# A change to a kernel

A Trainium2 kernel in raw Bass. Each change is traced through the code before it is run; then its result is given, and at the end why.

## The inputs

From the reference program:

~~~python
D_MODEL = 1024
BATCH = 1
SEQ = 256
DEPTH = 1
MIX_WIDTH = D_MODEL
FNET_WIDTH = MIX_WIDTH // 2
FNET_GROUPS = 4
FNET_GROUP_DIM = FNET_WIDTH // FNET_GROUPS
HEAD_DIM = 64
N_Q_HEADS = (MIX_WIDTH - FNET_WIDTH) // HEAD_DIM
N_KV_HEADS = 2
GQA_GROUP = N_Q_HEADS // N_KV_HEADS
ATTN_WIDTH = N_Q_HEADS * HEAD_DIM
KV_WIDTH = N_KV_HEADS * HEAD_DIM
IN_WIDTH = FNET_WIDTH + ATTN_WIDTH + 2 * KV_WIDTH
D_FF = 2752
GRID_W = 64
AXIS_DIM = HEAD_DIM // 2
ROPE_THETA = 10000.0
Q_BLOCK = 128
EPS = 1e-6
DEPTH_2 = 2
N_A = DEPTH_2 // 2
N_B = DEPTH_2 - N_A
CONV_W = 3
N_HEADS = 8
HEAD_DIM_2 = D_MODEL // N_HEADS
BLOCK = 256
TOPK = 3
Q_CHUNK = 32
ROT_DIM = HEAD_DIM_2 // 4
ROPE_THETA_2 = 500000.0
MEM_LEN = 256
MEM_HEADS = 4
MEM_HEAD_DIM = D_MODEL // MEM_HEADS
D_FF_2 = ((8 * D_MODEL + 3 * 256 - 1) // (3 * 256)) * 256
_drawn_inputs = setup_inputs
def setup_inputs(seed=0):
    out = dict(first_inputs(seed))
    for name, value in second_inputs(seed + 1).items():
        if name != "x":
            out[name + "_2"] = value
    return out
def setup_inputs(seed=0):
    import zlib
    import numpy as np
    out = dict(_drawn_inputs(seed))
    spreads = {}
    factors = {'fnet_b': 2.73,
     'q_norm': 8.0,
     'k_norm': 8.0,
     'norm_mem_2': 8.0,
     'norm_memkv_2': 8.0,
     'norm_ffn_2': 3.566,
     'norm_final_2': 2.799,
     'kv_norm_2': 8.0}
    for name, (base, spread) in spreads.items():
        noise = np.random.default_rng([zlib.crc32(name.encode()), seed]).standard_normal(out[name].shape)
        drawn = base * np.exp(spread * noise) if base else spread * noise
        out[name] = __import__('jax').numpy.asarray(drawn.astype(out[name].dtype))
    for name, factor in factors.items():
        out[name] = (out[name] * factor).astype(out[name].dtype)
    return out
~~~

## The kernel

This version passes the check below. Parts that the changes do not touch are left out, as marked.

~~~python
from contextlib import ExitStack
import numpy as np
import concourse.bass as bass
from concourse import mybir
F32 = mybir.dt.float32
F32R = mybir.dt.float32r
I32 = mybir.dt.int32
ALU = mybir.AluOpType
ACT = mybir.ActivationFunctionType
AX = mybir.AxisListType
P = 128
S = 256
D = 1024
KB = D // P
KP = KB // 2
NT = S // P
TILE = 16
RING = 3
FF = 22
WARM = 12
LAST = 2752 % P
EPS = 1e-6
GQ_DIM, MEM_DIM, MOBA_DIM = 64, 256, 128
GQ_HEADS = 10
# ... lines 25 to 39 left out
FIRST, COUNT = {}, {}
_t = 0
for _name, _n in STREAM:
    FIRST[_name], COUNT[_name] = _t, _n
# ... lines 44 to 59 left out
PAIR, OUT, EMPTIED, REST, RESTS, TAKEN = {}, {}, {}, {}, [], {}
# ... lines 61 to 64 left out
        PAIR[_name, _j] = _p
# ... lines 66 to 111 left out
SUMS = ["x0", "mem", "mix", "ffn2", "mix0", "mem0", "ffn0", "mix1", "mem1", "ffn1", "final"]
SUM = {n: i for i, n in enumerate(SUMS)}
FOLDED = [n for n in SUMS if n not in ("mix0", "final")]
FOLD = {n: i for i, n in enumerate(FOLDED)}
# ... lines 116 to 133 left out
def program(nc, weights, x_t, mem_t, vectors, consts, fourier, fnet_w, positions, out_t):
    ctx = ExitStack()
    with ctx:
        def sb(name, shape, dt=F32):
            return ctx.enter_context(nc.sbuf_tensor(name, shape, dt))
        def sem(name):
            return ctx.enter_context(nc.semaphore(name))
        raw = [sb(f"raw{i}", [P, TILE, P]) for i in range(RING)]
        wt = [sb(f"wt{i}", [P, 2, TILE, P], F32R) for i in range(RING)]
        x = sb("x", [P, KB, S])
        work = sb("work", [P, KB, S])
# ... lines 145 to 147 left out
        q_t = sb("q_t", [P, KB, S])
# ... lines 149 to 152 left out
        ones = sb("ones", [P, P])
# ... lines 154 to 166 left out
        root = sb("root", [P, 3, 2 * GQ_HEADS])
        table_s = sb("table_s", [P, NT])
        col_x = sb("col_x", [P, NT])
# ... lines 170 to 183 left out
        bank = ctx.enter_context(nc.psum_tensor("bank", [P, 8, 2 * S], F32))
        acc = [bank[:, 4 + i, :].rearrange("p (a s) -> p a s", a=2) for i in range(4)]
# ... lines 186 to 189 left out
        def v(name, i=0):
            if name == "gain2":
                return gain2[:, i:i + 1]
            a = VCOL[name][0] + i
            return vec[:, a:a + 1]
# ... lines 195 to 197 left out
        def both(t, n=2, rows=P):
# ... lines 199 to 203 left out
        landed = [sem(f"weights_landed{i}") for i in range(RING)]
        start_landed = [sem(f"start_landed{i}") for i in range(KP + 2 * (RING - 1))]
        start_hi, start_lo = sem("start_hi"), sem("start_lo")
        x_landed = [sem(f"x_landed{b}") for b in range(KP)]
        vec_landed, mem_landed, const_landed = sem("vec_landed"), sem("mem_landed"), sem("const_landed")
        fourier_landed = sem("fourier_landed")
        ones_set, pads_set = sem("ones_set"), sem("pads_set")
        weight_hi, weight_lo = sem("weight_hi"), sem("weight_lo")
        tile_done = sem("tile_done")
        taken, rest_copied, drained, copied_out = sem("taken"), sem("rest_copied"), sem("drained"), sem("copied_out")
        acc_done = sem("acc_done")
        gated, whole, h_rounded, h_split = sem("gated"), sem("whole"), sem("h_rounded"), sem("h_split")
        added, six_added = sem("added"), sem("six_added")
        rounded, split_done = sem("rounded"), sem("split_done")
        squared, folded, summed = sem("squared"), sem("folded"), sem("summed")
        factor, spread, spread_taken = sem("factor"), sem("spread"), sem("spread_taken")
        linked = sem("linked")
        trig_ready, trig_done = sem("trig_ready"), sem("trig_done")
        qk_squared, qk_sum, qk_root, qk_spread, qk_normed, qk_done = (
            sem(n) for n in ("qk_squared", "qk_sum", "qk_root", "qk_spread", "qk_normed", "qk_done"))
        v_turned, v_copied = sem("v_turned"), sem("v_copied")
        f_feat, f_feat_copied, f_seq, f_seq_copied, f_out, f_rounded, f_split = (
            sem(n) for n in ("f_feat", "f_feat_copied", "f_seq", "f_seq_copied", "f_out", "f_rounded", "f_split"))
        a_scores, a_max, a_exp, a_probs, a_turned, a_turned_copied, a_out, a_rounded, a_split = (
            sem(n) for n in ("a_scores", "a_max", "a_exp", "a_probs", "a_turned", "a_turned_copied", "a_out",
                             "a_rounded", "a_split"))
        z_whole, tap_begun, tap_whole, tap_scaled = (sem(n) for n in ("z_whole", "tap_begun", "tap_whole", "tap_scaled"))
        y_whole, y_rounded, y_split = sem("y_whole"), sem("y_rounded"), sem("y_split")
        x_scaled = sem("x_scaled")
        head_turned = sem("head_turned")
        out_gained, out_ready, stored = sem("out_gained"), sem("out_ready"), sem("stored")
        EMPTIES = {"added": added, "drained": drained, "copied_out": copied_out, "taken": taken}
# ... lines 236 to 265 left out
        def _(sp):
# ... lines 267 to 274 left out
            def tiles(t0, t1):
                for t in range(t0, t1):
                    sp.wait_ge(weight_lo, t - RING + 1)
                    sp.dma_start(raw[t % RING][:], weights[t]).then_inc(landed[t % RING], 16)
            def down_tiles(n):
                t0 = FIRST[f"down{n}"]
                for i in range(FF // 2):
                    slot = (t0 + i) % RING
                    sp.wait_ge(weight_lo, t0 + i - RING + 1)
# ... lines 284 to 306 left out
            for b in range(KP):
                sp.wait_ge(out_ready, b + 1)
                sp.dma_start(out_t[:, pair(b), :], work[:, pair(b), :]).then_inc(stored, 16)
            sp.wait_ge(stored, 16 * KP)
        @block.gpsimd
        def _(pool):
            pool.memset(ones[:], 1.0).then_inc(ones_set, 1)
            pool.memset(weigh[:, :, 0:1], 1.0).then_inc(ones_set, 1)
            pool.memset(z_s[:, :, 0:2], 0.0).then_inc(pads_set, 1)
            def conv():
                pool.wait_ge(spread_taken, SUM["mix0"] + 1)
# ... lines 318 to 326 left out
        def _(pe):
            def with_hi(out, hi, a, first):
                return pe.matmul(out, hi, a.rearrange("p a s -> p (a s)"), start=first, stop=False, skip_group_check=True)
            def with_rest(out, lo, a, last):
                return pe.matmul(out[:, S:2 * S], lo, a[:, 0, :], start=False, stop=last, skip_group_check=True)
            def square_tile(t, out, a, ready=None, beside={}, in_parts=False, ks=(0, KB), ms=2, cuts=(), narrow=False):
                w = wt[t % RING]
                for k0, k1 in zip((ks[0], *cuts), (*cuts, ks[1])):
                    if k0 == 0 and not in_parts:
                        pe.wait_ge(weight_hi, t + 1)
                    for k in range(k0, k1):
# ... lines 338 to 342 left out
                        for m in range(ms):
                            if narrow:
                                for i in range(2):
                                    pe.matmul(out[:, m, 0:S], w[:, 0, m * KB + k, :], a[:, k, i, :], start=k == i == 0, stop=False,
                                              skip_group_check=True)
# ... lines 348 to 351 left out
                    for k in range(k0, k1):
                        for m in range(ms):
                            home = out[:, m, 0:S] if narrow else out[:, m, S:2 * S]
                            mm = pe.matmul(home, w[:, 1, m * KB + k, :], a[:, k, 0, :], start=False, stop=k == KB - 1,
                                           skip_group_check=True)
                if ks[1] == KB:
                    mm.then_inc(tile_done, 1)
            def narrow_values(t, out, a, w, beside, ks):
# ... lines 360 to 371 left out
                for k in range(*ks):
                    for n in range(NT):
                        mm = pe.matmul(o[n], a[:, k, 0, tok[n]], w[:, 1, :, k, :], start=False, stop=k == KB - 1, skip_group_check=True)
                if ks[1] == KB:
                    mm.then_inc(tile_done, 1)
            def value_tile(t, out, a, beside={}, ks=(0, KB), narrow=False):
# ... lines 378 to 390 left out
                for k in range(*ks):
                    for n in range(NT):
                        mm = pe.matmul(o[n][:, 1], a[:, k, 1, tok[n]], w[:, 0, :, k, :], start=False, stop=k == KB - 1,
                                       skip_group_check=True)
                if ks[1] == KB:
                    mm.then_inc(tile_done, 1)
# ... lines 397 to 401 left out
                    pe.wait_ge(EMPTIES[by], count)
            def banks_for(name, j, fresh=True):
                if fresh:
                    emptied(name, j)
                return pair_banks(name, j)
            def sums(name, ks=None):
                pe.wait_ge(ones_set, 2)
                if SUM[name]:
                    pe.wait_ge(spread_taken, SUM[name])
                cols = 2 if name == "mix0" else 1
                at = acc[0] if name == "final" else stat
                blocks = [0] if name in FOLD else list(range(KB))
                if name in FOLD:
                    pe.wait_ge(folded, FOLD[name] + 1)
                for k in blocks[slice(*ks) if ks else slice(None)]:
                    if name not in FOLD and k % 2 == 0:
                        pe.wait_ge(squared, KP * SUM[name] + k // 2 + 1)
                    if name == "final" and k == KB - 1:
                        pe.wait_ge(squared, KP * SUM[name] + KP + 1)
                    for n in range(NT):
                        mm = pe.matmul(at[:, 0, cols * n:cols * (n + 1)], work[:, k, n * P:(n + 1) * P],
                                       weigh[:, k, 0:cols], start=k == 0 and n == 0, stop=k == blocks[-1], skip_group_check=True)
                if not ks or ks[1] == len(blocks):
                    mm.then_inc(summed, 1)
            def spread_diagonal(count, half, at=stat):
                pe.wait_ge(factor, count)
                for t in range(NT):
                    mm = pe.matmul(at[:, half, t * P:(t + 1) * P], ones[:], diag[:, t, :], start=True, stop=True)
                mm.then_inc(spread, 1)
            def spread_factor(name):
                spread_diagonal(DIAG[name], 1, acc[0] if name == "final" else stat)
            def norm(name, start=False):
                if start:
                    return {1: {7: lambda: sums(name)}, 2: {5: lambda: spread_factor(name)}}
                if name not in DIAG:
                    return {1: {1: lambda: sums(name)}}
                return {1: {1: lambda: sums(name)}, 2: {3: lambda: spread_factor(name)}}
            def gate_up(n, name):
                phase = f"gu{n}"
                t0 = FIRST[phase]
                for j in range(FF):
                    ready = operand(name) if j == 0 else None
                    in_parts = n == 0 and j < RING
                    if in_parts and j == 0:
                        ready = lambda k: operand(name)(k) + (
# ... lines 447 to 449 left out
                    square_tile(t0 + j, banks_for(phase, j), xn, ready=ready, in_parts=in_parts,
                                beside=norm(name, n == 0).get(j, {}), ms=1 if j == FF - 1 and n < 2 else 2,
                                cuts=((2, 4, 6) if j == 0 else (4,)) if in_parts else (6,) if j == 0 else ())
            def down(n_ffn, norm_name, beside={}):
                name = f"down{n_ffn}"
                t0 = FIRST[name]
                def run(i, half0, d, ks, ms):
                    w = wt[(t0 + i) % RING]
                    blocks = [(8 * half0 + 4 * n + m, k, m, bank[:, 2 * PAIR[name, 2 * d + m // 2] + m % 2, :],
                               slice(0, LAST if k == FF - 1 and n_ffn < 2 else P))
                              for n, k in enumerate(ks) for m in ms]
                    for at, k, m, out, r in blocks:
                        with_hi(out, w[r, 0, at, :], h[r, k], k == 0)
                    if ks[0] % 4 == 2 * d and ms[0] == 0:
                        pe.wait_ge(weight_lo, t0 + i + 1)
                    for at, k, m, out, r in blocks:
                        mm = with_rest(out, w[r, 1, at, :], h[r, k], k == FF - 1)
                        if k == FF - 1 and (d, m) in ((0, 1), (0, 3), (1, 1), (1, 2)):
                            mm.then_inc(acc_done, 1)
                    return mm
                def pass_begins(d):
                    if d:
                        pe.wait_ge(spread_taken, SUM[norm_name] + 1)
                    emptied(name, 2 * d)
                    emptied(name, 2 * d + 1)
                for i in range(FF // 2):
                    if i in beside:
                        beside[i]()
                    pe.wait_ge(weight_hi, t0 + i + 1)
                    if i == 0:
                        pass_begins(0)
                    if i <= FF // 4:
                        pe.wait_ge(h_split, FF * n_ffn + min(4 * i + 4, FF))
                    if i < FF // 4:
                        mm = run(i, 0, 0, range(4 * i, 4 * i + 4), range(4))
                    elif i == FF // 4:
                        run(i, 0, 0, (FF - 2, FF - 1), range(4))
                        pass_begins(1)
                        mm = run(i, 1, 1, (0, 1), range(4))
                    elif i < FF // 2 - 1:
                        mm = run(i, 0, 1, range(4 * i - FF, 4 * i - FF + 4), range(4))
                    else:
                        for m in range(4):
                            mm = run(i, 0, 1, range(FF - 4, FF), (m,))
                    mm.then_inc(tile_done, 1)
            def residual(name, ready, b0=0, b1=KP, ks=None):
                for b in range(b0, b1):
                    k0, k1 = ks or (BEGUN.get(name, {}).get(b, 0), KB)
                    square_tile(FIRST[name] + b, banks_for(name, b, k0 == 0), h, ready=ready if b < 2 else None, ks=(k0, k1),
                                cuts=(6,) if b == 0 and k0 < 6 < k1 else ())
            def part(kind, j, ks=(0, KB), **more):
                what = PARTS[kind][j][0]
                t, out = FIRST[kind] + j, banks_for(kind, j, ks[0] == 0)
                if kind == "moba":
# ... lines 504 to 506 left out
                if what == "v":
                    value_tile(t, out, src, ks=ks, beside=more.get("beside", {}), narrow=kind in NARROW)
                else:
                    square_tile(t, out, src, ks=ks, narrow=kind in NARROW, **more)
# ... lines 511 to 516 left out
            def grouped_attention(ready):
                halves = [slice(i * GQ_DIM, (i + 1) * GQ_DIM) for i in range(2)]
                def scores(p):
# ... lines 520 to 522 left out
                    for t in range(NT):
                        for i, rows in enumerate(halves):
                            mm = pe.matmul(acc[i][:, t, :], q_t[rows, p, t * P:(t + 1) * P], gk_t[rows, :], start=True, stop=True)
                    mm.then_inc(a_scores, 2)
                def turn(u):
# ... lines 528 to 530 left out
                    for t in range(NT):
                        for kt in range(NT):
                            mm = pe.transpose(acc[2][:, kt, t * P:(t + 1) * P], probs[u % 2][:, t, kt * P:(kt + 1) * P], c("ident"))
                    mm.then_inc(a_turned, 1)
                scores(0)
                for p in range(4):
# ... lines 537 to 548 left out
                    for kt in range(NT):
                        for i, rows in enumerate(halves):
                            mm = pe.matmul(acc[3][rows, 0, :], v_s[:, kt, rows], probs_t[i][:, kt, :],
                                           start=kt == 0, stop=kt == NT - 1, skip_group_check=True)
                    mm.then_inc(a_out, 2)
                pieces("gqa", 3, 3, ready)
                residual(OUTPUT["gqa"], ready)
            def attention(kind, ready):
                u0, units = UNIT0[kind], plan(kind)
                def scores(n):
# ... lines 559 to 564 left out
                    for t in range(NT):
                        keys = (t + 1) * P if a["causal"] else S
                        for i in range(len(a["q"])):
                            mm = pe.matmul(acc[u % 2][:, t, 0:keys], a["q"][i][:, t * P:(t + 1) * P],
                                           a["k"][i][:, 0:keys], start=i == 0, stop=i == len(a["q"]) - 1)
                    mm.then_inc(a_scores, 1)
# ... lines 571 to 575 left out
                for n, a in enumerate(units):
# ... lines 577 to 580 left out
                    for t in range(NT):
                        for kt in range(t + 1 if a["causal"] else NT):
                            mm = pe.transpose(acc[2][:, kt, t * P:(t + 1) * P], probs[u % 2][:, t, kt * P:(kt + 1) * P],
                                              c("ident"))
                    mm.then_inc(a_turned, 1)
# ... lines 586 to 591 left out
                    for i, val in enumerate(a["v"]):
                        for kt in range(NT):
                            q0 = kt * P if a["causal"] else 0
                            mm = pe.matmul(acc[3][:, i, q0:S], val[:, kt, :], probs_t[u % 2][:, kt, q0:S],
                                           start=kt == 0, stop=kt == NT - 1, skip_group_check=True)
                    mm.then_inc(a_out, 1)
# ... lines 598 to 606 left out
            def head_sums():
                pe.wait_ge(qk_squared, 3)
                for t in range(NT):
                    for b in range(GQ_HEADS // 2):
                        at = GQ_HEADS * t + 2 * b
                        mm = pe.matmul(stat[:, 0, at:at + 2], qk_sq[b][:, t * P:(t + 1) * P], c("head_ones"),
                                       start=True, stop=True)
                mm.then_inc(qk_sum, 1)
            def head_factors():
                pe.wait_ge(qk_root, 1)
                for i in range(GQ_HEADS):
                    b, rows = i // 2, slice(i % 2 * GQ_DIM, (i % 2 + 1) * GQ_DIM)
                    for t in range(NT):
                        at = GQ_HEADS * t + i
                        mm = pe.matmul(acc[(b + 1) // 2][rows, (b + 1) % 2, t * P:(t + 1) * P],
                                       root[:, 1, at:at + 1].to_broadcast([P, GQ_DIM]), c("ident"), start=True, stop=True)
                    if i in (1, 5, 9):
                        mm.then_inc(qk_spread, 1)
            def feature_sums(g):
# ... lines 626 to 628 left out
                for n in range(NT):
                    mm = pe.matmul(feat[:, n, :], work[:, g, n * P:(n + 1) * P], dft_feature, start=True, stop=True)
                mm.then_inc(f_feat, 1)
# ... lines 632 to 636 left out
            for n in range(NT):
                mm = pe.transpose(acc[3][:, 0, n * P:(n + 1) * P], gv_t[:, n * P:(n + 1) * P], c("ident"))
            mm.then_inc(v_turned, 1)
            part("gqa", 0, ks=(0, 2))
            for g in range(4):
# ... lines 642 to 645 left out
                for n in range(NT):
                    pe.matmul(seq[:, 0, :], f_s[:, n, 0:P], dft_cos[:, n, :], start=n == 0, stop=False)
                    mm = pe.matmul(seq[:, 0, :], f_s[:, n, P:2 * P], dft_sin[:, n, :], start=False, stop=n == NT - 1)
                mm.then_inc(f_seq, 1)
# ... lines 650 to 657 left out
                pe.matmul(acc[3][:, 1, :], f_w[:, g, :], probs_t[g % 2][:, 0, :], start=True, stop=True).then_inc(f_out, 1)
# ... lines 659 to 666 left out
            for ks in ((0, 6), (6, KB)):
                for b in range(2):
                    residual("conv_out", lambda k: [(y_split, k // 2 + 1)], b, b + 1, ks)
# ... lines 670 to 674 left out
                    part(kind, j, **(dict(ready=operand(kind)) if j == first else {}), beside=norm(kind).get(j - first, {}))
                attention(kind, lambda k: [(a_split, UNIT0[kind] + k // 2 + 1)])
            memory_attention(0)
            gate_up(2, "ffn0")
            down(2, "ffn0")
            for j in range(AHEAD["moba"]):
                part("moba", j, **({0: dict(ready=operand("kv")), 3: dict(ready=operand("mix1"))}.get(j, {})),
                     beside=norm("mix1").get(j, {}))
            attention("moba", lambda k: [(a_split, UNIT0["moba"] + k + 1)])
            memory_attention(1)
            gate_up(3, "ffn1")
            down(3, "ffn1", {FF // 2 - 1: lambda: sums("final", (0, 4))})
            sums("final", (4, KB))
            spread_factor("final")
        @block.scalar
        def _(act):
            act.dma_start(vec[:], vectors).then_inc(vec_landed, 16)
            act.wait_ge(ones_set, 2)
            act.activation(small[:, 0, 0, :], ones[:, 0:NT], ACT.Copy)
            def split(t):
                if t >= TILES:
                    return
                act.wait_ge(landed[t % RING], landings(t))
                act.wait_ge(tile_done, t - RING + 1)
                act.activation(wt[t % RING][:, 0], raw[t % RING][:], ACT.Copy).then_inc(weight_hi, 1)
            def after(t):
                split(t + RING)
            def rest(name, j, col=None, factors=0):
                i, src = REST[name, j], pair_banks(name, j)[:, :, S:2 * S]
                act.wait_ge(tile_done, FIRST[name] + j + 1)
                if i >= 3:
                    out_of(act, *RESTS[i - 3])
                if col is None:
                    act.activation(rest_s[i % 3][:], src, ACT.Copy).then_inc(rest_copied, 1)
                else:
                    act.wait_ge(factor, factors)
# ... lines 711 to 713 left out
            def rest_part(kind, j):
                what, i = PARTS[kind][j]
                if kind == "moba":
                    src = pair_banks(kind, j)
                    if what == "q":
                        act.wait_ge(tile_done, FIRST[kind] + j + 1)
                        act.activation(q_t[:, pair(i), :], src[:, :, 0:S], ACT.Copy).then_inc(copied_out, 1)
                    elif what == "v":
                        act.wait_ge(tile_done, FIRST[kind] + j + 1)
# ... lines 723 to 734 left out
            def square_pair(b, src):
                act.activation(work[:, pair(b), :], src[:, pair(b), :], ACT.Square).then_inc(squared, 1)
            def stream_pair(b, write, gain, name):
                act.wait_ge(added, KP * ADD[write] + b + 1)
                if gain:
                    round_pair(b, x, gain, xn)
                if b == 0:
                    act.wait_ge(summed, SUM[name])
# ... lines 743 to 748 left out
            def gate_up(n):
                phase = f"gu{n}"
                t0 = FIRST[phase]
                for j in range(FF):
# ... lines 753 to 764 left out
                    act.wait_ge(whole, FF * n + j + 1)
                    act.activation(h[0:rows, j, 0, :], gate, ACT.Copy).then_inc(h_rounded, 1)
                    if n == 0 and 3 <= j < 3 + KP:
                        if j == 3:
                            act.wait_ge(mem_landed, 16)
                            act.wait_ge(summed, SUM["mem"])
                        square_pair(j - 3, mem)
            def down(n, gain, name, at_3=None):
                write = f"down{n}"
                t0 = FIRST[write]
                for i in range(FF // 2 - 2):
                    after(t0 + i)
                    if i == 2 and at_3:
                        at_3()
                    if i in (6, 7):
                        stream_pair(i - 6, write, gain, name)
                after(t0 + FF // 2 - 2)
                stream_pair(2, write, gain, name)
                if gain:
                    stream_pair(3, write, gain, name)
                    after(t0 + FF // 2 - 1)
                    return
                for k, told, count in ((KB - 2, six_added, 1), (KB - 1, added, KP * ADD[write] + KP)):
                    act.wait_ge(told, count)
                    act.activation(work[:, k, :], x[:, k, :], ACT.Square).then_inc(squared, 1)
            def exponential_table():
                act.activation(table_s[:], ones[:, 0:NT], ACT.Exp)
            def grouped_attention():
# ... lines 793 to 800 left out
                def turned(u):
# ... lines 802 to 804 left out
                    act.activation(probs_t[u % 2], acc[2], ACT.Copy).then_inc(a_turned_copied, 1)
# ... lines 806 to 823 left out
            def attention(kind):
# ... lines 825 to 845 left out
                for n, a in enumerate(units):
# ... lines 847 to 851 left out
                    if a["causal"]:
                        act.activation(probs_t[u % 2][:, 0, :], acc[2][:, 0, :], ACT.Copy)
                        act.activation(probs_t[u % 2][:, 1, P:S], acc[2][:, 1, P:S], ACT.Copy).then_inc(a_turned_copied, 1)
                    else:
                        act.activation(probs_t[u % 2], acc[2], ACT.Copy).then_inc(a_turned_copied, 1)
# ... lines 857 to 864 left out
                    act.activation(h[a["rows"], b0:b1, 0, :], acc[3][a["rows"], 0:b1 - b0, :], ACT.Copy).then_inc(a_rounded, 1)
                later(len(units) - 1)
            def start(i, tile, k0, k1, whole_tile):
                act.wait_ge(start_landed[i], 16)
                act.activation(rows_of(wt[tile][:, 0], k0, k1), rows_of(raw[tile][:], k0, k1),
                               ACT.Copy).then_inc(weight_hi if whole_tile else start_hi, 1)
# ... lines 871 to 894 left out
            def features_copied(g):
# ... lines 896 to 898 left out
                act.activation(probs[g % 2], feat, ACT.Copy).then_inc(f_feat_copied, 1)
# ... lines 900 to 902 left out
            act.activation(v_s[:, :, 0:P], acc[3][:, 0, :].rearrange("p (t d) -> p t d", t=NT), ACT.Copy).then_inc(v_copied, 1)
            for g in range(4):
# ... lines 905 to 907 left out
                act.activation(probs_t[g % 2][:, 0, :], seq[:, 0, :], ACT.Copy).then_inc(f_seq_copied, 1)
# ... lines 909 to 911 left out
                act.activation(h[:, g, 0, :], acc[3][:, 1, :], ACT.Identity, bias=v("fnet_b", g)).then_inc(f_rounded, 1)
# ... lines 913 to 924 left out
            for p in range(KP):
                for m in range(2):
# ... lines 927 to 932 left out
                    act.activation(tap_s[:, m, :], z_s[:, m, 2:S + 2], ACT.Copy, scale=v("conv_w", 2 * KB + k)).then_inc(tap_begun, 1)
# ... lines 934 to 936 left out
                act.activation(h[:, pair(p), 0, :], tap_s, ACT.Copy).then_inc(y_rounded, 1)
# ... lines 938 to 953 left out
            down(2, "kv_norm", "mix1", second_memory_operand)
# ... lines 955 to 960 left out
                rest_part("moba", j)
                if j < AHEAD["moba"] - 1:
                    after(FIRST["moba"] + j)
            attention("moba")
            stream("moba_o", "norm_mem1", "mem1")
            after(FIRST["mem1"] - 1)
            ahead("mem1")
            attention("mem1")
            stream("mem_o1", "norm_ffn1", "ffn1")
            after(FIRST["gu3"] - 1)
            gate_up(3)
            down(3, None, "final")
            for k in range(KB):
                e = act.activation(q_t[:, k, :], x[:, k, :], ACT.Copy, scale=v("norm_final", k))
            e.then_inc(out_gained, 1)
        @block.vector
        def _(dve):
            links = [0]
            def link(e):
                links[0] += 1
                e.then_inc(linked, 1)
                dve.wait_ge(linked, links[0])
            def split(t):
# ... lines 984 to 986 left out
                dve.tensor_tensor(wt[t % RING][:, 1], raw[t % RING][:], wt[t % RING][:, 0].bitcast(F32),
                                  ALU.subtract).then_inc(weight_lo, 1)
            def after(t):
                split(t + RING - 1)
            def rest_pair(name, b, src, gain, dst):
                dve.wait_ge(rounded, KP * OPERAND[name] + b + 1)
                for k in range(2 * b, 2 * b + 2):
                    e = dve.scalar_tensor_tensor(dst[:, k, 1, :], src[:, k, :], v(gain, k), dst[:, k, 0, :].bitcast(F32),
                                                 ALU.mult, ALU.subtract)
                e.then_inc(split_done, 1)
            def add(out, home, scale):
                link(dve.scalar_tensor_tensor(home, out[:, :, S:2 * S], scale, home, ALU.mult, ALU.add))
                return dve.scalar_tensor_tensor(home, out[:, :, 0:S], scale, home, ALU.mult, ALU.add)
            def add_pair(write, b, scale):
                if write in DOWNS:
                    dve.wait_ge(acc_done, KP * DOWNS[write] + b + 1)
                else:
                    dve.wait_ge(tile_done, FIRST[write] + b + 1)
                add(pair_banks(write, b), x[:, pair(b), :], scale).then_inc(added, 1)
            def add_final_banks(write, scale, told=None):
                out = pair_banks(write, KP - 1)
                dve.wait_ge(acc_done, KP * DOWNS[write] + KP)
                e = add(out[:, 0:1], x[:, KB - 2:KB - 1, :], scale)
                if told:
                    e.then_inc(told, 1)
                dve.wait_ge(tile_done, FIRST[write] + FF // 2)
                add(out[:, 1:2], x[:, KB - 1:KB, :], scale).then_inc(added, 1)
            def fold(name, b):
                dve.wait_ge(squared, KP * SUM[name] + b + 1)
                link(dve.tensor_tensor(work[:, 0:2, :], work[:, 0:2, :], work[:, pair(b), :], ALU.add))
                if b == KP - 1:
                    dve.tensor_tensor(work[:, 0, :], work[:, 0, :], work[:, 1, :], ALU.add).then_inc(folded, 1)
            def stream(write, gain, name):
                def add(b):
                    if write == "conv_out":
                        dve.wait_ge(x_scaled, 3 * (b + 1))
                    add_pair(write, b, 1.0)
                values_first = name.startswith("mem")
                for b in range(3):
                    if b == 2 and values_first:
                        after(FIRST[write] + b)
                    add(b)
                    if b:
                        rest_pair(name, b - 1, x, gain, xn)
                    if b == 2:
                        fold(name, 1)
# ... lines 1033 to 1051 left out
            def on_diagonal(col):
                for t in range(NT):
                    e = dve.tensor_scalar(diag[:, t, :], c("ident"), col[:, t:t + 1], None, ALU.mult)
                e.then_inc(factor, 1)
            def factors(name, col, at=stat):
                dve.wait_ge(summed, SUM[name] + 1)
                link(dve.tensor_scalar(root[:, 0, 0:NT], at[:, 0, 0:NT], 1.0 / D, EPS, ALU.mult, ALU.add))
                inverse_root(NT, to=col[:])
                if name in DIAG:
                    on_diagonal(col)
            def spread_to(name, r):
                dve.wait_ge(spread, DIAG[name])
                dve.tensor_copy(r[:], stat[:, 1, :]).then_inc(spread_taken, 1)
                dve.wait_ge(spread_taken, SUM[name] + 1)
# ... lines 1066 to 1073 left out
            def scaled(name, j, dst, r):
                if name in NARROW:
                    dve.wait_ge(tile_done, FIRST[name] + j + 1)
# ... lines 1077 to 1080 left out
            def gate_up(n, name):
                phase = f"gu{n}"
                t0 = FIRST[phase]
# ... lines 1084 to 1089 left out
                def scaled_halves(j):
# ... lines 1091 to 1093 left out
                    dve.tensor_tensor(sum_s, pair_banks(phase, j)[:, 0, 0:S], sum_s, ALU.add).then_inc(taken, 1)
# ... lines 1095 to 1099 left out
                def multiplied(j, rows=P):
                    gate, up = (gu_s[j % 3][0:rows, i, :] for i in range(2))
                    dve.wait_ge(gated, FF * n + j + 1)
                    dve.tensor_tensor(gate, gate, up, ALU.mult).then_inc(whole, 1)
                def rest(j, rows=P):
                    dve.wait_ge(h_rounded, FF * n + j + 1)
# ... lines 1106 to 1118 left out
                for j in range(FF):
# ... lines 1120 to 1129 left out
                    if n == 0 and 5 <= j < 4 + KP:
                        fold("mem", j - 4)
                rest(FF - 1, LAST if n < 2 else P)
            def down(n, gain, name, scale, between={}):
                write, told = f"down{n}", "mix1" if name == "kv" else name
                t0 = FIRST[write]
                for i in range(FF // 2 - 1):
                    after(t0 + i)
                    if i in between:
                        between[i]()
                    if i in (6, 7):
                        add_pair(write, i - 6, scale)
                    if i in (7, 8) and gain:
                        rest_pair(name, i - 7, x, gain, xn)
                if told in FOLD:
                    fold(told, 1)
                add_pair(write, 2, scale)
                add_final_banks(write, scale, None if gain else six_added)
                if gain:
                    rest_pair(name, 2, x, gain, xn)
                    if told in FOLD:
                        fold(told, 2)
                    rest_pair(name, 3, x, gain, xn)
                    if told in FOLD:
                        fold(told, 3)
                after(t0 + FF // 2 - 1)
            def part(kind, j):
# ... lines 1157 to 1160 left out
                if what == "v":
                    col, src, at = col_m if of_memory else col_x, pair_banks(kind, j), REST[kind, j]
# ... lines 1163 to 1167 left out
                elif what == "q":
                    whole_of(kind, j, q_t[:, pair(i), :], drained)
                else:
                    scaled(kind, j, k_t[:, pair(i), :], (r_m if of_memory else r_x)[:])
            def query_factors(kind):
                e = dve.tensor_scalar(q_scale[:, 0, :], col_x[:], SCALE[kind], None, ALU.mult)
                if kind != "moba":
                    e.then_inc(spread_taken, 1)
                    dve.wait_ge(spread_taken, SUM[kind] + 1)
                link(dve.tensor_scalar(q_scale[:, 1, :], col_x[:], -SCALE[kind], None, ALU.mult))
            def turn(what, j):
# ... lines 1179 to 1185 left out
                dve.tensor_tensor(head, head, partner, ALU.add).then_inc(head_turned, 1)
# ... lines 1187 to 1281 left out
            def start(tile, k0, k1, sem_hi, count, sem_lo):
                dve.wait_ge(sem_hi, count)
                dve.tensor_tensor(rows_of(wt[tile][:, 1], k0, k1), rows_of(raw[tile][:], k0, k1),
                                  rows_of(wt[tile][:, 0], k0, k1).bitcast(F32), ALU.subtract).then_inc(sem_lo, 1)
            dve.wait_ge(vec_landed, 16)
            for b in range(KP):
                start(0, 2 * b, 2 * b + 2, *((start_hi, b + 1, start_lo) if b < KP - 1 else (weight_hi, 1, weight_lo)))
                rest_pair("x0", b, x, "ffn1_norm", xn)
            for t in range(1, RING):
                start(t, 0, KB // 2, start_hi, KP - 1 + t, start_lo)
                start(t, KB // 2, KB, weight_hi, t + 1, weight_lo)
            for b in range(1, KP):
                fold("x0", b)
            a, b = VCOL["final_norm"][0], VCOL["norm_mix0"][0]
            dve.tensor_tensor(gain2[:], vec[:, a:a + KB], vec[:, b:b + KB], ALU.mult)
            dve.tensor_tensor(weigh[:, :, 1], vec[:, a:a + KB], vec[:, a:a + KB], ALU.mult)
            dve.wait_ge(const_landed, CONST_DMAS)
            gate_up(0, "x0")
            def memory_rest(name, gain):
                for b in range(KP):
                    rest_pair(name, b, mem, gain, mn)
            def memory_factors():
                factors("mem", col_m)
            def memory_spread():
                memory_rest("memkv0", "norm_memkv0")
                spread_to("mem", r_m)
            down(0, "mix_norm", "mix", 0.5, {1: memory_factors, 3: memory_spread})
            factors("mix", col_x)
            after(FIRST["w_in"])
            spread_to("mix", r_x)
            def head_group(g):
                return q_t[:, 5:6, :] if g == 0 else q_t[:, 2 * g - 2:2 * g, :]
# ... lines 1314 to 1318 left out
            def head_rope(g):
# ... lines 1320 to 1327 left out
                dve.tensor_tensor(part_t, part_t, partner, ALU.add).then_inc(qk_done, 1)
            def group_rest(g):
                dve.wait_ge(f_rounded, g + 1)
                dve.scalar_tensor_tensor(h[:, g, 1, :], acc[3][:, 1, :], v("fnet_b", g), h[:, g, 0, :].bitcast(F32),
                                         ALU.add, ALU.subtract).then_inc(f_split, 1)
            def heads_in(j):
# ... lines 1334 to 1337 left out
                dve.wait_ge(tile_done, FIRST["w_in"] + 1)
# ... lines 1339 to 1365 left out
            def trig():
# ... lines 1367 to 1376 left out
                dve.tensor_scalar(quarter, quarter, -1.0, float(np.pi / 2), ALU.mult, ALU.add).then_inc(trig_ready, 1)
            down(1, "gain2", "mix0", 0.5, {1: trig})
            dve.wait_ge(summed, SUM["mix0"] + 1)
# ... lines 1380 to 1394 left out
            for p in range(KP):
                for m in range(2):
# ... lines 1397 to 1409 left out
                    dve.scalar_tensor_tensor(tap, z[:, 0:S], v("conv_w", k), tap, ALU.mult, ALU.add).then_inc(tap_whole, 1)
# ... lines 1411 to 1462 left out
            after(FIRST["moba"] + 3)
            part("moba", 4)
            turn("q", 1)
            attention("moba")
            stream("moba_o", "norm_mem1", "mem1")
            after(FIRST["mem1"] - 1)
            memory_attention("mem1")
            stream("mem_o1", "norm_ffn1", "ffn1")
            after(FIRST["gu3"] - 1)
            gate_up(3, "ffn1")
            down(3, None, "final", 1.0)
            factors("final", col_x, acc[0])
            dve.wait_ge(spread, DIAG["final"])
            dve.wait_ge(out_gained, 1)
            for b in range(KP):
                dve.tensor_tensor(work[:, pair(b), :], q_t[:, pair(b), :], both(acc[0][:, 1, :]), ALU.mult).then_inc(out_ready, 1)
def column_blocks(w):
    n = w.shape[1] // (2 * P)
    return w.reshape(KB, P, n, 2, P).transpose(2, 1, 3, 0, 4).reshape(n, P, TILE, P)
def row_blocks(w):
    n = w.shape[0] // (2 * P)
    return w.reshape(n, 2, P, KB, P).transpose(0, 2, 1, 3, 4).reshape(n, P, TILE, P)
def gate_up_blocks(gate, up):
    whole = gate.shape[1] // P * P
    both = np.stack([a[:, :whole].reshape(D, -1, P) for a in (gate, up)], axis=2).reshape(D, 2 * whole)
    both = np.concatenate([both, gate[:, whole:], up[:, whole:]], axis=1)
    return column_blocks(np.pad(both, ((0, 0), (0, 2 * FF * P - both.shape[1]))))
def down_blocks(w):
    return row_blocks(np.pad(w, ((0, FF * P - w.shape[0]), (0, 0))))
# ... lines 1492 to 1573 left out
~~~

## The check

Each version is built for the chip and then run in the instruction-level simulator with its race detector on. The run must end, and the outputs must be finite and agree with the reference within bounds. A version can fail by a data race, a semaphore race, a deadlock, NaN or inf, wrong values, a read of memory that it has not written, or a refusal by the build. The simulator fills memory that was never written with NaN and refuses most reads of bytes that still belong to an earlier tile.

## Change 1, to the kernel above

~~~diff
--- before.py
+++ after.py
@@ -214,6 +214,7 @@
         acc_done = sem("acc_done")
         gated, whole, h_rounded, h_split = sem("gated"), sem("whole"), sem("h_rounded"), sem("h_split")
         added, six_added = sem("added"), sem("six_added")
+        halved, lows_done, mean_whole, root_taken = (sem(n) for n in ("halved", "lows_done", "mean_whole", "root_taken"))
         rounded, split_done = sem("rounded"), sem("split_done")
         squared, folded, summed = sem("squared"), sem("folded"), sem("summed")
         factor, spread, spread_taken = sem("factor"), sem("spread"), sem("spread_taken")
@@ -410,11 +411,13 @@
                     pe.wait_ge(spread_taken, SUM[name])
                 cols = 2 if name == "mix0" else 1
                 at = acc[0] if name == "final" else stat
-                blocks = [0] if name in FOLD else list(range(KB))
+                blocks = [0] if name in FOLD else [0, 4, 5, 6, 7] if name == "final" else list(range(KB))
                 if name in FOLD:
                     pe.wait_ge(folded, FOLD[name] + 1)
+                if name == "final":
+                    pe.wait_ge(halved, 1)
                 for k in blocks[slice(*ks) if ks else slice(None)]:
-                    if name not in FOLD and k % 2 == 0:
+                    if name not in FOLD and k % 2 == 0 and (k or name != "final"):
                         pe.wait_ge(squared, KP * SUM[name] + k // 2 + 1)
                     if name == "final" and k == KB - 1:
                         pe.wait_ge(squared, KP * SUM[name] + KP + 1)
@@ -467,6 +470,19 @@
                         if k == FF - 1 and (d, m) in ((0, 1), (0, 3), (1, 1), (1, 2)):
                             mm.then_inc(acc_done, 1)
                     return mm
+                def final_run(i):
+                    w, out = wt[(t0 + i) % RING], bank[:, 2 * PAIR[name, 3] + 1, :]
+                    ks = range(FF - 4, FF)
+                    for n, k in enumerate(ks):
+                        with_rest(out, w[:, 1, 4 * n + 3, :], h[:, k], False)
+                    for n, k in enumerate(ks):
+                        mm = pe.matmul(out[:, S:2 * S], w[:, 0, 4 * n + 3, :], h[:, k, 1, :], start=False, stop=k == FF - 1,
+                                       skip_group_check=True)
+                    mm.then_inc(lows_done, 1)
+                    for n, k in enumerate(ks):
+                        mm = pe.matmul(out[:, 0:S], w[:, 0, 4 * n + 3, :], h[:, k, 0, :], start=False, stop=k == FF - 1,
+                                       skip_group_check=True)
+                    return mm
                 def pass_begins(d):
                     if d:
                         pe.wait_ge(spread_taken, SUM[norm_name] + 1)
@@ -490,7 +506,10 @@
                         mm = run(i, 0, 1, range(4 * i - FF, 4 * i - FF + 4), range(4))
                     else:
                         for m in range(4):
-                            mm = run(i, 0, 1, range(FF - 4, FF), (m,))
+                            if n_ffn == 3 and m == 3:
+                                mm = final_run(i)
+                            else:
+                                mm = run(i, 0, 1, range(FF - 4, FF), (m,))
                     mm.then_inc(tile_done, 1)
             def residual(name, ready, b0=0, b1=KP, ks=None):
                 for b in range(b0, b1):
@@ -683,8 +702,8 @@
             attention("moba", lambda k: [(a_split, UNIT0["moba"] + k + 1)])
             memory_attention(1)
             gate_up(3, "ffn1")
-            down(3, "ffn1", {FF // 2 - 1: lambda: sums("final", (0, 4))})
-            sums("final", (4, KB))
+            down(3, "ffn1", {FF // 2 - 1: lambda: sums("final", (0, 1))})
+            sums("final", (1, 5))
             spread_factor("final")
         @block.scalar
         def _(act):
@@ -969,8 +988,13 @@
             stream("mem_o1", "norm_ffn1", "ffn1")
             after(FIRST["gu3"] - 1)
             gate_up(3)
+            act.activation(table_s[:], ones[:, 0:NT], ACT.Sqrt)
             down(3, None, "final")
-            for k in range(KB):
+            for k in range(KB - 2):
+                act.activation(q_t[:, k, :], x[:, k, :], ACT.Copy, scale=v("norm_final", k))
+            act.wait_ge(mean_whole, 1)
+            act.activation(root[:, 1, 0:NT], root[:, 0, 0:NT], ACT.Sqrt).then_inc(root_taken, 1)
+            for k in range(KB - 2, KB):
                 e = act.activation(q_t[:, k, :], x[:, k, :], ACT.Copy, scale=v("norm_final", k))
             e.then_inc(out_gained, 1)
         @block.vector
@@ -1007,10 +1031,16 @@
                 out = pair_banks(write, KP - 1)
                 dve.wait_ge(acc_done, KP * DOWNS[write] + KP)
                 e = add(out[:, 0:1], x[:, KB - 2:KB - 1, :], scale)
+                home, final = x[:, KB - 1:KB, :], out[:, 1:2]
                 if told:
                     e.then_inc(told, 1)
+                    dve.wait_ge(lows_done, 1)
+                    link(dve.scalar_tensor_tensor(home, final[:, :, S:2 * S], scale, home, ALU.mult, ALU.add))
+                    dve.wait_ge(tile_done, FIRST[write] + FF // 2)
+                    dve.scalar_tensor_tensor(home, final[:, :, 0:S], scale, home, ALU.mult, ALU.add).then_inc(added, 1)
+                    return
                 dve.wait_ge(tile_done, FIRST[write] + FF // 2)
-                add(out[:, 1:2], x[:, KB - 1:KB, :], scale).then_inc(added, 1)
+                add(final, home, scale).then_inc(added, 1)
             def fold(name, b):
                 dve.wait_ge(squared, KP * SUM[name] + b + 1)
                 link(dve.tensor_tensor(work[:, 0:2, :], work[:, 0:2, :], work[:, pair(b), :], ALU.add))
@@ -1143,6 +1173,10 @@
                         rest_pair(name, i - 7, x, gain, xn)
                 if told in FOLD:
                     fold(told, 1)
+                if not gain:
+                    dve.wait_ge(squared, KP * SUM[name] + 2)
+                    link(dve.tensor_tensor(work[:, 0:2, :], work[:, 0:2, :], work[:, 2:4, :], ALU.add))
+                    dve.tensor_tensor(work[:, 0, :], work[:, 0, :], work[:, 1, :], ALU.add).then_inc(halved, 1)
                 add_pair(write, 2, scale)
                 add_final_banks(write, scale, None if gain else six_added)
                 if gain:
@@ -1471,7 +1505,15 @@
             after(FIRST["gu3"] - 1)
             gate_up(3, "ffn1")
             down(3, None, "final", 1.0)
-            factors("final", col_x, acc[0])
+            m, y, t = (root[:, i, 0:NT] for i in range(3))
+            dve.wait_ge(summed, SUM["final"] + 1)
+            dve.tensor_scalar(m, acc[0][:, 0, 0:NT], 1.0 / D, EPS, ALU.mult, ALU.add).then_inc(mean_whole, 1)
+            dve.wait_ge(root_taken, 1)
+            link(dve.reciprocal(y, y))
+            link(dve.tensor_tensor(t, y, y, ALU.mult))
+            link(dve.scalar_tensor_tensor(t, t, -0.5, m, ALU.mult, ALU.mult))
+            link(dve.scalar_tensor_tensor(col_x[:], t, 1.5, y, ALU.add, ALU.mult))
+            on_diagonal(col_x)
             dve.wait_ge(spread, DIAG["final"])
             dve.wait_ge(out_gained, 1)
             for b in range(KP):
~~~

### Trace

1. The diff, hunk by hunk.
   - Four new semaphores: `halved`, `lows_done`, `mean_whole`, `root_taken`.
   - PE `sums`: for "final", the block list becomes `[0, 4, 5, 6, 7]`. A `halved` wait is added and the `squared` wait at k = 0 is dropped.
   - PE `down`: new `final_run(i)` on tile slot `(t0 + i) % RING`, bank `2 * PAIR[name, 3] + 1` and `h[:, 18..21]`. It increments `lows_done`.
   - PE `down` loop: for `n_ffn == 3`, m = 3 at i = 10 goes to `final_run`.
   - PE tail: the `sums("final", ...)` slices become (0, 1) and (1, 5).
   - ACT tail: a Sqrt on `table_s`; the `q_t` copies are split 6 + 2 around a Sqrt from `root[:, 0]` to `root[:, 1]`.
   - DVE `add_final_banks`: when `told` is given, the last block's add is split, the `S:2 * S` half after `lows_done` and the `0:S` half after `tile_done`.
   - DVE `down`: when there is no gain, work blocks 0 to 3 are folded into block 0 and `halved` is incremented.
   - DVE tail: `factors("final", ...)` is replaced by a mean, ACT's root, a reciprocal and one Newton step into `col_x`.

2. Semaphores. Each new one has a single increment and waits for 1: `halved` and `mean_whole` come from DVE, `lows_done` from PE, `root_taken` from ACT. `if n_ffn == 3 and m == 3` sits in the `else` branch, which runs only at i = 10, so `final_run` is called once. `told` is `six_added` only when `gain` is None, which is only `down(3, None, "final", 1.0)`. No wait can be met by a different increment.

3. Are the sums complete? `SUM["final"]` is 10 and KP is 4. The first call takes `blocks[0:1]` = [0], with `start` true at n = 0; 1 is not `len(blocks)` = 5, so `summed` does not move. The second call takes [4, 5, 6, 7]: `squared` waits of 43 at k = 4, 44 at k = 6 and 45 at k = 7. `stop` comes at 7, and `ks[1]` = 5 increments `summed`. Column n = 1 starts with `start=False` on a bank whose bits the n = 0 start cleared, so it overwrites. Nothing is counted twice.

4. Does the fold race with ACT's squares or PE's read? DVE waits for `squared` 42, which covers pairs 0 and 1. It adds blocks 2 and 3 into 0 and 1, links, adds 1 into 0, and increments `halved`. PE waits for `halved` before reading `work[:, 0]`. ACT's later squares write blocks 4 to 7. The final output overwrites `work` only after `spread`, which follows the sums on PE. This access is ordered.

5. Can `halved` deadlock? PE waits for it at i = 10. DVE reaches the fold after its loop i = 0..9, whose `after(t0 + 8)` already splits the last tile, t0 + 10. Pairs 0 and 1 need `acc_done` from the d = 0 pass, which ends at i = 5. ACT's `stream_pair` 0 and 1 come at its i = 6 and 7, before it waits for pair 2. Part of `stream_pair` is left out, but the printed dependencies run one way: PE first pass, DVE add, ACT square, DVE fold, PE i = 10. No cycle.

6. Is `final_run` arithmetically the same as `run(..., (3,))`? The old code did `with_hi(out, w_hi, h[r, k])`, giving w_hi·h_hi in 0:S and w_hi·h_lo in S:2S, then w_lo·h_hi into S:2S. The new code issues four `with_rest` (w_lo·h_hi), four w_hi·h_lo, then four w_hi·h_hi. The indices `4 * n + 3` are 3, 7, 11, 15, equal to `8 * 0 + 4 * n + m`. `PAIR[name, 2 * d + m // 2]` is pair 3, second bank. The `weight_lo` wait was made in m = 0's `run` (18 % 4 = 2 = 2·d). `acc_done` for d = 1 needs only m = 1 and m = 2, so no increment is lost. `mm` carries `lows_done` on the eighth matmul and `tile_done` on the twelfth. Values agree.

7. Does the early read keep away from PE's bank? Each entry of `bank` is one bank: `[P, 8, 2 * S]` of fp32 is 512 × 4 = 2048 bytes. `out` in `final_run` is that whole bank B = `2 * PAIR[name, 3] + 1`. After `lows_done`, PE goes straight on with four `pe.matmul(out[:, 0:S], ...)` into bank B on all 128 partitions, waiting for nothing. DVE does `dve.wait_ge(lows_done, 1)` and then reads `final[:, :, S:2 * S]`, with `final = out[:, 1:2]` the same bank B, all partitions.

8. Is there any order between those four matmuls and that read? The only later wait is `tile_done`, which stands after the read. DVE never signals PE in between. The columns are disjoint, but the Trainium skill's PSUM page says a TensorE write and a VectorE read of one bank and quadrant at once raise `PSUM_COLLISION` even at disjoint columns, and that guarding must be by bank, not by address. The version before the change waited for `tile_done` before touching bank B, and `acc_done` at (1, 2) releases a different bank.

9. Can timing hide the overlap? Before this read DVE has the two-instruction add of block 6, released by the end of m = 2. PE meanwhile runs eight 256-column matmuls, then the four others. If DVE is ready, the read begins exactly as the four matmuls begin, and one 256-column fp32 read lasts a good part of their time. Only a late DVE would miss them, and nothing makes it late. The suspicion stands: an unordered bank conflict.

10. The ACT and DVE tail. `root[:, 0]` is written by DVE and read by ACT after `mean_whole`; `root[:, 1]` is written by ACT and read by DVE after `root_taken`. The Newton step is y·(1.5 − 0.5·m·y²), with a `link` between dependent operations, ending in `col_x` and `on_diagonal`, which increments `factor` as before. ACT reaches the `mean_whole` wait after all its squares, so `summed` can arrive. `q_t` blocks 6 and 7 still precede `out_gained`. The Sqrt operands are small fp32 SBUF slices already written. This closes.

11. The split add itself: `home` is written by the low-half operation, linked, then by the high half after `tile_done`; `added` fires last. ACT's block 7 waits for the full `added` count. This closes apart from step 8.

12. Weighing. Sums, fold, arithmetic and the tail all hold. The one fault is the DVE read of bank B between `lows_done` and `tile_done` while PE writes the other half of that bank. It occurs near the end of the last down projection, on the ordinary schedule. The forecast is a PSUM bank conflict, reported as a race; the remaining doubt is whether the two accesses happen to miss each other or are judged by address only.

Verdict before the run: it fails with a data race (chance of passing: 17 in 100).

### Result

The version failed with a data race.

~~~text
PsumBankConflict: PSUM bank conflict (core 0): DVE READ(bank) and the earlier PE WRITE(bank) both use PSUM bank 3, partitions 0-31, and nothing orders them: the earlier instruction is PE instruction #7178 and engine DVE is only synchronized with PE instructions through #7174.
Prior Instruction I-8674 :  PE Matmult out=[dt.float32@bank_set+1536:[[4096, 128], [1, 256]]] in=[dt.float32r@h_set+10752:[[11264, 128], [1, 256]], dt.float32r@wt0_set+1920:[[4096, 128], [1, 128]]] start_tensor_calc=False stop_tensor_calc=True tile_size=(128, 128) tile_position=(0, 0)  update:S[tile_done]++1
Current Instruction I-13017 : DVE TensorScalarPtr wait:S[lows_done]>=1 out=[dt.float32@x_set+1792:[[2048, 128], [1, 256]]] in=[dt.float32@bank_set+1792:[[4096, 128], [1, 256]], 1, dt.float32@x_set+1792:[[2048, 128], [1, 256]]] op0=AluOpType.mult reverse0=False op1=AluOpType.add reverse1=False apply_transpose=False is_tensor_scalar_addr=False is_scalar_tensor_tensor=True is_tensor_tensor_scan=False negate_second_output=False  update:S[linked]++1
~~~

## Trying a fix

Steps 7 and 8 found it. DVE I-13017 is the linked low-half read of bank 3, released by `lows_done` at PE #7174. PE I-8674, #7178, ends the four 0:S matmuls there. A separate bank keeps the early add without stalling PE.

~~~diff
--- before.py
+++ after.py
@@ -481,5 +481,5 @@
                     mm.then_inc(lows_done, 1)
                     for n, k in enumerate(ks):
-                        mm = pe.matmul(out[:, 0:S], w[:, 0, 4 * n + 3, :], h[:, k, 0, :], start=False, stop=k == FF - 1,
+                        mm = pe.matmul(acc[1][:, 0, :], w[:, 0, 4 * n + 3, :], h[:, k, 0, :], start=n == 0, stop=k == FF - 1,
                                        skip_group_check=True)
                     return mm
@@ -1036,7 +1036,7 @@
                     e.then_inc(told, 1)
                     dve.wait_ge(lows_done, 1)
-                    link(dve.scalar_tensor_tensor(home, final[:, :, S:2 * S], scale, home, ALU.mult, ALU.add))
+                    link(add(final, home, scale))
                     dve.wait_ge(tile_done, FIRST[write] + FF // 2)
-                    dve.scalar_tensor_tensor(home, final[:, :, 0:S], scale, home, ALU.mult, ALU.add).then_inc(added, 1)
+                    dve.scalar_tensor_tensor(home, acc[1][:, 0:1, :], scale, home, ALU.mult, ALU.add).then_inc(added, 1)
                     return
                 dve.wait_ge(tile_done, FIRST[write] + FF // 2)
~~~

After `lows_done` PE writes bank 5 only, so DVE can add both finished halves of bank 3 and take the last four products after `tile_done`. The risk is the left-out `PAIR` table. Bank 4 holds the open final sums during the second pass, so its pair, with bank 5, is likely from the first pass; the `halved` wait then orders DVE's earlier reads before the new `start`. Regrouping the sum changes only rounding. Chance of passing: 88 in 100.

The patched version passed the check.

The pass confirms that moving the last four products to bank 5 removes the conflict: the patch cures it and keeps the early add. It costs a bank and a third DVE add; the patched version was not run on a chip. The forecast's "PE writes bank 5 only" is false: `sums("final", (1, 5))` then writes bank 4. That bank 5 was free was a guess resting on the left-out `PAIR` table; the check raised nothing against it.

## Why change 1 failed

The PSUM page of the Trainium skill decides this: engines must be kept apart by bank and 32-partition quadrant, not by address. Before the change DVE added both halves of the last block after `dve.wait_ge(tile_done, FIRST[write] + FF // 2)`, an increment carried by PE's last matmul into that bank.

On hardware the output can be wrong too (not run): the same page measured a TensorE write against a VectorE read of one bank and quadrant, disjoint columns included. Where the two streams overlapped in time it gave `PSUM_COLLISION` and status 1004, and the readers mostly got wrong data, near the edge of the overlap even without the error.

The trace in hindsight. Steps 7 and 8 decided it. The result settles step 12's doubt about judging "by address only": the checker objects although the columns are disjoint.

Step 9's "nothing makes it late" is a guess about DVE timing. The report does not rest on it, because the checker objects to the missing order. Step 5 rests partly on left-out lines of `stream_pair`, as it says. The failing run stopped at the conflict and said nothing of the tail in step 10; the patched version leaves that tail and the fold of steps 4 and 5 as they were, and passes. Step 11's split add was itself changed by the patch, so its original form was not tested to the end. No second fault showed.

To carry over. When a PSUM result is released early by halves, check that the producing engine has no later write anywhere in that bank and quadrant that is left unordered against the read; disjoint columns do not separate TensorE from VectorE.
